# A change to a kernel

A Trainium2 kernel in raw Bass. Each change is traced through the code before it is run; then its result is given, and at the end why.

## The inputs

From the reference program:

~~~python
D_MODEL = 1024
BATCH = 1
SEQ = 512
DEPTH = 1
EPS = 1e-6
NEG = -1e30
A_HEADS = 8
A_KV_HEADS = 2
A_HEAD_DIM = 64
WINDOW = 128
BLOCK = 128
N_BUCKETS = 32
MAX_DISTANCE = 128
B_HEADS = 8
Q_LORA = 384
KV_LORA = 256
NOPE_DIM = 64
ROPE_DIM = 32
V_DIM = 64
ROPE_THETA = 10000.0
A_WIDTH = A_HEADS * A_HEAD_DIM
B_WIDTH = B_HEADS * V_DIM
MIX_WIDTH = A_WIDTH + B_WIDTH
IN_SPLITS = (A_WIDTH, A_KV_HEADS * A_HEAD_DIM, A_KV_HEADS * A_HEAD_DIM, Q_LORA, KV_LORA, ROPE_DIM)
IN_WIDTH = sum(IN_SPLITS)
N_EXPERTS = 16
EXPERT_FF = 1024
CAPACITY_FACTOR = 2
GRID_W = 64
CTX_LEN = 256
N_MIXERS = 2
A_HEADS_2 = 4
A_DK = 128
A_DV = 256
N_DIR = 2
CHUNK = 64
D_FF = 2816
A_PROJ = 2 * A_HEADS_2 * A_DK + A_HEADS_2 * A_DV + D_MODEL + 2 * N_DIR * A_HEADS_2
N_A = sum(1 for i in range(DEPTH) if i % N_MIXERS == 0)
N_B = DEPTH - N_A
_drawn_inputs = setup_inputs
def setup_inputs(seed=0):
    out = dict(first_inputs(seed))
    for name, value in second_inputs(seed + 1).items():
        if name != "x":
            out[name + "_2"] = value
    return out
def setup_inputs(seed=0):
    import zlib
    import numpy as np
    out = dict(_drawn_inputs(seed))
    spreads = {}
    factors = {'a_sink': 8.0,
     'b_mod_2': 3.183,
     'g_mix_2': 3.853,
     'g_ffn_2': 5.35,
     'a_head_gain_2': 8.0,
     'f_b_conv_2': 8.0}
    for name, (base, spread) in spreads.items():
        noise = np.random.default_rng([zlib.crc32(name.encode()), seed]).standard_normal(out[name].shape)
        drawn = base * np.exp(spread * noise) if base else spread * noise
        out[name] = __import__('jax').numpy.asarray(drawn.astype(out[name].dtype))
    for name, factor in factors.items():
        out[name] = (out[name] * factor).astype(out[name].dtype)
    return out
~~~

## The kernel

This version passes the check below. Parts that the changes do not touch are left out, as marked.

~~~python
from contextlib import ExitStack
import math
import numpy as np
import concourse.bass as bass
from concourse import mybir
F32 = mybir.dt.float32
F32R = mybir.dt.float32r
ALU = mybir.AluOpType
ACT = mybir.ActivationFunctionType
AX = mybir.AxisListType
P = 128
S = 512
D = 1024
NT = S // P
KD = D // P
HALF = 512
# ... lines 17 to 22 left out
NEXP, CAP, PAIRS = 16, 64, 8
# ... lines 24 to 35 left out
NCHUNK = 24 * PAIRS
RING = 0
W_IN, W_QB, W_KVB, W_O = 0, 11520, 13824, 16384
XR = 24576
# ... lines 40 to 42 left out
QKV = 43136
SPARE = 51328
WORDS = 53190
SHARED = {
# ... lines 47 to 52 left out
    "act_moe": "x_sil x_aT x_xe_a x_xT_a x_ye_a x_yhi",
    "dve_moe": "x_selcur x_onehot x_GT x_xe_d x_xT_d x_gcol x_act x_ye_d x_ylo x_add",
    "pe_mlstm": "pe_cb pe_Ms pe_Mt pe_Mo pe_yT pe_w2",
    "pe_ffn": "pe_hF pe_up pe_dn",
    "act_stats": "ssq1 rs1s sqBq sqBk st2s sqA sqG rO2 ssq2 rs2s ssq3 rs3s rsAs rsMs ssq4 rs4s ssq5 rs5s",
# ... lines 58 to 61 left out
    "act_proj": "xn_a hT_a hT_h hcT_h phi wg_hi gexp gln kl kc v_a floor osig",
    "act_mlstm": "cnh cb Df Db Mp_a ptM_a ym yT_h w2hi",
    "act_ffn": "cv1 cs gh whi hh",
    "pool_ffn": "hl gl_lo",
    "dve_stats": "rs1e rs1 stA stA_e stA_r stC_e stC_r st2r st2e st2i rO1 rO3 rs2e rs2 rs3e rs3 rsAe rsA rsMe rsM rs4e rs4 rs5e rs5",
    "dve_setup": "csil0 ones cols0 cols cols2 bvec qcols",
    "dve_front": "xT_l wi_l z_d zqk qT_d cT",
# ... lines 69 to 75 stand in the diff
    "dve_proj": "xs hT hT_m plo wg_lo gl gc gabs lf bc cc mm bm Mn cn ql v_d mcol",
    "dve_mlstm": "cnl Mw Mw1 Mw3 Mw2 Mr Mp_d ptM_d yn yT_l w2lo x2m x2",
    "dve_ffn": "xf hF_d hm cv0 cv gm x3m x3 fin wlo",
}
# ... lines 80 to 89 left out
    def inc(self, name, key=0, by=1):
        shared = SEM_OF.get(name, name)
        self.count[shared] = self.count.get(shared, 0) + by
        self.here[name, key] = self.count[shared]
        return self.sem(name), by
    def at(self, name, key=0):
        return self.sem(name), self.value(name, key)
# ... lines 97 to 122 left out
def program(nc, I, out, known):
# ... lines 124 to 128 left out
    with ctx:
        M = Marks(nc, ctx, known)
        inc, at = M.inc, M.at
        base = -(-nc.sbuf_base // 32) * 32
        SB = ctx.enter_context(nc.sbuf_tensor("sb", [P, WORDS], F32))
# ... lines 134 to 138 left out
        R_ACT = place("r_act", QKV + 3072, 5120, F32R)
        R_H = place("r_h", QKV, 6144, F32R)
        RAW = place("raw", 0, 12288, F32)
        CONV = place("conv", SPARE, 3 * S, F32)
        PS = ctx.enter_context(nc.psum_tensor("ps", [P, 8 * HALF], F32))
        def sb(off, *shape):
            n = int(np.prod(shape))
            v = SB[:, off:off + n]
            if len(shape) == 2:
                return v.rearrange("p (a b) -> p a b", a=shape[0])
            if len(shape) == 3:
                return v.rearrange("p (a b c) -> p a b c", a=shape[0], b=shape[1])
            return v
        def view(v, *shape):
            return v.rearrange("p (a b) -> p a b", a=shape[0])
        def bank(b, n=HALF):
# ... lines 155 to 169 left out
        ssq, rs = small(16), small(16)
# ... lines 171 to 202 left out
        x_res = sb(XR, NT, D)
# ... lines 204 to 279 left out
        gfin = sb(QKV + 2048, D)
# ... lines 281 to 287 left out
        def p_raw(n):
            return RAW[:, n % 3 * 2048:(n % 3 + 1) * 2048]
        def p_lo(n):
            return R_LOW[:, n % 3 * 2048:(n % 3 + 1) * 2048]
        def p_hi(n):
            return R_LOW[:, 6144 + n % 3 * 2048:6144 + (n % 3 + 1) * 2048]
# ... lines 294 to 331 left out
        def scatter_bank(i, n):
            return (4, 5, 6, 7, 0, 3, 4, 5)[n] if i == PAIRS - 1 else 4 + n % 2
# ... lines 334 to 336 left out
        def _(pe):
            owner = {}
            turn = [0]
            def claim(b, *freed_by):
                for m in owner.get(b, ()):
                    pe.wait_ge(*at(*m))
                owner[b] = freed_by
                return b
# ... lines 345 to 368 left out
            def keep_busy(b, count):
                for _ in range(count):
                    pe.matmul(bank(b), ident, x_res[:, 0, 0:HALF], start=True, stop=True)
# ... lines 372 to 603 left out
            for t in range(NT):
# ... lines 605 to 610 left out
                if t == 1:
                    claim(7, ("lgm", 0))
# ... lines 613 to 621 left out
            keep_busy(x, 1)
# ... lines 623 to 626 left out
            def gather(i):
                pe.wait_ge(*at("x_onehot", i))
                for hf in range(2):
                    claim(6 + hf, ("x_xe_" + "da"[hf], i))
# ... lines 631 to 638 left out
                claim(5, ("x_gcol", i))
# ... lines 640 to 642 left out
            def turn_xe(i):
                pe.wait_ge(*at("x_xe_d", i))
                pe.wait_ge(*at("x_xe_a", i))
                for j in range(2):
                    claim(6 + j, ("x_xT_" + "da"[j], i))
# ... lines 648 to 651 left out
            def turn_act(i, e):
                claim(3, ("x_aT", (i, e)))
                pe.wait_ge(*at("x_act", (i, e)))
                for fb in range(4):
                    c, odd = divmod(fb, 2)
                    tr = pe.transpose(bank(3)[:, fb * P:(fb + 1) * P], act[:, 256 * c + odd:256 * (c + 1):2], ident)
                tr.then_inc(*inc("x_pe_aT", (i, e)))
            def scatter(i, n):
                t, hf = divmod(n, 2)
                if n == 0:
                    pe.wait_ge(*at("x_GT", i))
                if n < 2:
                    pe.wait_ge(*at("x_yhi", (i, n)))
                    pe.wait_ge(*at("x_ylo", (i, n)))
                b = claim(scatter_bank(i, n), ("x_add", (i, n)))
                pe.matmul(bank(b), GT[:, t * P:(t + 1) * P], yehi[:, hf * HALF:(hf + 1) * HALF], start=True, stop=False)
                pe.matmul(bank(b), GT[:, t * P:(t + 1) * P], yelo[:, hf * HALF:(hf + 1) * HALF],
                          start=False, stop=True).then_inc(*inc("x_pe_sc", (i, n)))
            def weights(i, n, b, lhsT, adds=None):
                for ch in range(4):
                    c = 24 * i + 4 * n + ch
# ... lines 673 to 688 left out
            for i in range(PAIRS):
                pe.wait_ge(*at("x_xT_d", i))
                pe.wait_ge(*at("x_xT_a", i))
                weights(i, 0, claim(0, ("x_sil", (i, 0))), tokens(0))
                weights(i, 1, claim(1, ("x_act", (i, 0))), tokens(0), adds=0)
                weights(i, 2, claim(2, ("x_sil", (i, 1))), tokens(1), adds=4)
                turn_act(i, 0)
                claim(4, ("x_GT", i))
                pe.wait_ge(*at("x_selcur", i))
                pe.matmul(bank(4), selcur, posr, start=True, stop=True).then_inc(*inc("x_pe_posb", i))
                weights(i, 3, claim(0, ("x_act", (i, 1))), tokens(1))
                if i + 1 < PAIRS:
                    gather(i + 1)
                pe.wait_ge(*at("x_aT", (i, 0)))
                weights(i, 4, claim(1, ("x_ye_a", (i, 0)), ("x_ye_d", (i, 0))), hidden(0))
                turn_act(i, 1)
                if i + 1 < PAIRS:
# ... lines 706 to 714 stand in the diff
            con = hcT_hi, hcT_lo, CTXN
            def gate_rows(hi, lo, n, name, rounded, rests):
                x = nb(name, (name, 0))
# ... lines 718 to 735 left out
            gate_rows(*lat, "gl", "hT_h", ("hT_l", "hT_m"))
            def m_bcast(h, d):
                claim(6, ("cb", (h, d)))
                claim(7, ("cb", (h, d)))
                row = ident_r[:, 32 * d + h:32 * d + h + 1].broadcast_to([36, P])
                for part in (cn_hi, cn_lo):
                    pe.matmul(PS[:, 6 * HALF + 256:7 * HALF], row, part[:, 0:CTXN], start=(part is cn_hi), stop=(part is cn_lo))
                for part in (cn_hi, cn_lo):
# ... lines 744 to 750 stand in the diff
                        if m_ == 0 and name == "kc":
                            gate_rows(*con, "gc", "hcT_h", ("hcT_l", "hcT_l"))
                        for h in (2 * j, 2 * j + 1):
                            c = slice(h % 2 * P, (h % 2 + 1) * P)
# ... lines 755 to 758 left out
                    continue
                for tt in range(NCT if (kind, j) in (("v", 0), ("v", 1)) else 0, 6 if kind == "v" else NT):
                    x = nb((kind, j, tt), ("v_" + "da"[tt % 2], (j, tt)) if kind == "v" else ("osig", (j, tt)))
                    (hi, lo, n), t = (lat, tt) if kind == "o" else (con, tt) if tt < 2 else (lat, tt - 2)
                    for k in range(KD):
                        c = slice(t * P, (t + 1) * P)
# ... lines 765 to 778 left out
            def m_scores(u):
                h, n = divmod(u, 4)
                b = 2 * (u % 2)
                claim(b, ("Mw", u))
                claim(b + 1, ("Mw", u))
                pe.matmul(PS[:, b * HALF + 256:(b + 1) * HALF], qTm[:, h, n * P:(n + 1) * P], kTm[:, h, 0:CTXN], start=True, stop=True)
                pe.matmul(bank(b + 1), qTm[:, h, n * P:(n + 1) * P], kTm[:, h, CTXN:ALLN], start=True, stop=True).then_inc(*inc("pe_Ms", u))
            def m_values(u):
                h = u // 4
                x = 6 + u % 2
                claim(x, ("ym", u))
# ... lines 790 to 803 left out
            for u in range(16):
# ... lines 805 to 809 left out
                claim(4, ("ptM_a", u))
                claim(5, ("ptM_d", u))
# ... lines 812 to 916 left out
        def _(eng):
# ... lines 918 to 968 left out
            for t in range(NT):
# ... lines 970 to 985 left out
                act_(junk[:, 640:672], zr[:, t, 768:800], ACT.Square, scale=ROPE ** -0.5,
                     accum_out=st[:, t, 12:13]).then_inc(*inc("zsqC", t))
# ... lines 988 to 1001 left out
            def a_exp(b):
                eng.wait_ge(*at("negA", b))
                for i in range(4):
                    x = 4 * b + i
                    t_ = pA[:, 4 * (b % 2) + i, 0:a_width(b)]
                    act_(t_, t_, ACT.Exp, bias=negA[:, x:x + 1], accum_out=sumA[:, x:x + 1]).then_inc(*inc("Ae", (b, i)))
# ... lines 1008 to 1010 left out
            for b in range(8):
# ... lines 1012 to 1023 left out
                act_(sqA[:, n % 2, 2 * g:2 * g + 2, :], bank(bank_of["Ao", b], 256).rearrange("p (a q) -> p a q", a=2),
                     ACT.Square).then_inc(*inc("sqA", b))
# ... lines 1026 to 1033 left out
            for t in range(NT):
                s_ = sqB[t % 2]
# ... lines 1036 to 1041 left out
                act_(s_[:, 0:768], qb[:, t, :], ACT.Square).then_inc(*inc("sqBq", t))
# ... lines 1043 to 1048 left out
                act_(s_[:, 768:1280].rearrange("p (h w) -> p h w", w=NOPE),
                     kb[:, t, :].rearrange("p (h w) -> p h w", w=BW)[:, :, 0:NOPE], ACT.Square).then_inc(*inc("sqBk", t))
                eng.wait_ge(*at("st2e", t))
                act_(st2[:, :, t, :], st2[:, :, t, :], ACT.Sqrt).then_inc(*inc("st2s", t))
# ... lines 1053 to 1059 left out
            def b_exp(u):
# ... lines 1061 to 1063 left out
                act_(pB[u % 4], bank(bank_of["Bs", u]), ACT.Exp, bias=negB[:, u:u + 1],
                     accum_out=sumB[:, u:u + 1]).then_inc(*inc("Be", u))
            def b_out(g):
# ... lines 1067 to 1069 left out
                act_(sqG[:, g % 2, :] if g >= 2 else sumO[:, 1, 256 * g:256 * g + 256], bank(bank_of["Bo", g], 256),
                     ACT.Square).then_inc(*inc("sqG", g))
# ... lines 1072 to 1095 left out
            act_(rO, rO, ACT.Sqrt).then_inc(*inc("rO2"))
# ... lines 1097 to 1102 left out
            for t in range(NT):
# ... lines 1104 to 1111 left out
                if t == 1:
                    eng.wait_ge(*at("rsce"))
                    act_(rs[:, 12:14], rs[:, 12:14], ACT.Sqrt).then_inc(*inc("rscs"))
                for hf in range(2):
                    eng.wait_ge(*at("x1", (t, 1, hf)))
                    act_(junk2[:, hf * HALF:(hf + 1) * HALF], x_res[:, t, hf * HALF:(hf + 1) * HALF], ACT.Square,
                         accum_out=ssq[:, 4 + 2 * t + hf:5 + 2 * t + hf]).then_inc(*inc("ssq2", (t, hf)))
                eng.wait_ge(*at("rs2e", t))
                act_(rs[:, 4 + t:5 + t], rs[:, 4 + t:5 + t], ACT.Sqrt).then_inc(*inc("rs2s", t))
                if t == 0:
                    eng.wait_ge(*at("xc_in"))
                    for tt in range(NCT):
                        if tt:
                            eng.wait_ge(*at("ssqc", tt - 1))
                        act_(sb(SLOT_AT[7], D), xc[tt], ACT.Square, accum_out=ssq[:, 12 + tt:13 + tt]).then_inc(*inc("ssqc", tt))
                if t == 1:
                    eng.wait_ge(*at("rsc"))
                    for tt in range(NCT):
                        copy(xc[tt], xc[tt], scale=rs[:, 12 + tt:13 + tt]).then_inc(*inc("xc", tt))
# ... lines 1131 to 1150 left out
            for i in range(PAIRS):
# ... lines 1152 to 1157 left out
                copy(actT[0], bank(3).rearrange("p (k q) -> p k q", k=4)).then_inc(*inc("x_aT", (i, 0)))
                if i + 1 < PAIRS:
                    x_rows(i + 1)
                eng.wait_ge(*at("x_pe_aT", (i, 1)))
                copy(actT[1], bank(3).rearrange("p (k q) -> p k q", k=4)).then_inc(*inc("x_aT", (i, 1)))
                y_rows(i, 0)
                if i + 1 < PAIRS:
# ... lines 1165 to 1167 left out
                for hf, done in enumerate(("x_ye_a", "x_ye_d")):
                    s_ = slice(hf * HALF, (hf + 1) * HALF)
                    eng.wait_ge(*at(done, (i, 1)))
                    copy(yehi[:, s_], ye[:, s_], scale=gcol[:, i % 2:i % 2 + 1]).then_inc(*inc("x_yhi", (i, hf)))
            def round_proj(n):
                eng.wait_ge(*at(f"proj{n % 3}", n))
                if n >= 3:
# ... lines 1175 to 1180 stand in the diff
                    eng.wait_ge(*at("ssq3", t - 1))
                act_(sb(T16, D), x_res[:, t, :], ACT.Square, accum_out=ssq[:, 8 + t:9 + t]).then_inc(*inc("ssq3", t))
            def root(t):
                eng.wait_ge(*at("rs3e", t))
                act_(rs[:, 8 + t:9 + t], rs[:, 8 + t:9 + t], ACT.Sqrt).then_inc(*inc("rs3s", t))
# ... lines 1186 to 1189 left out
            squares(3)
            root(2)
            root(3)
# ... lines 1193 to 1199 stand in the diff
            for k in range(KD):
                if k % 4 == 1:
                    eng.wait_ge(*at("pe_hT", k))
# ... lines 1203 to 1207 left out
            round_proj(1)
# ... lines 1209 to 1232 left out
            for n, (kind, j) in enumerate(PROJ):
                if n + 2 < len(PROJ):
                    round_proj(n + 2)
# ... lines 1236 to 1295 left out
            def round_w2(i, half):
                eng.wait_ge(*at(f"w2_in{i}"))
                c = slice(half * 2048, (half + 1) * 2048)
                copy(wo2_hi[i][:, c], wo2_raw[i][:, c]).then_inc(*inc("w2hi", (i, half)))
            eng.wait_ge(*at("rsAe"))
            act_(rsv[:, :, 0:3], rsv[:, :, 0:3], ACT.Sqrt).then_inc(*inc("rsAs"))
# ... lines 1302 to 1307 left out
            act_(rsv[:, :, 3:4], rsv[:, :, 3:4], ACT.Sqrt).then_inc(*inc("rsMs"))
# ... lines 1309 to 1313 left out
            def round_piece(q):
# ... lines 1315 to 1318 left out
                for half in range(2):
                    if PIECES[q] == ("down", 5) and half:
                        continue
# ... lines 1322 to 1325 left out
            for t in range(NT):
                eng.wait_ge(*at("x2", (1, t)))
                act_(sb(Z + 4096, D), x_res[:, t, :], ACT.Square, accum_out=ssq[:, t:t + 1]).then_inc(*inc("ssq4", t))
                eng.wait_ge(*at("rs4e", t))
                act_(rs[:, t:t + 1], rs[:, t:t + 1], ACT.Sqrt).then_inc(*inc("rs4s", t))
# ... lines 1331 to 1333 left out
            for q, (kind, j) in enumerate(PIECES):
# ... lines 1335 to 1338 left out
                for f in (2 * j, 2 * j + 1) if kind == "up" else ():
                    if f == GROUP:
                        eng.wait_ge(*at("x3", (0, 3, 1)))
# ... lines 1342 to 1344 left out
                    copy(conv[:, f % 3, :], bank(bank_of["gate", f]), scale=col2[:, C_CONV + NF + f:C_CONV + NF + f + 1],
                         bias=col2[:, C_BCONV + f:C_BCONV + f + 1]).then_inc(*inc("cv1", f))
                    eng.wait_ge(*at("cv", f))
                    act_(conv[:, f % 3, :], conv[:, f % 3, :], ACT.Silu).then_inc(*inc("cs", f))
# ... lines 1349 to 1354 stand in the diff
                eng.wait_ge(*at("rs5e", t))
                act_(rs[:, 8 + t:9 + t], rs[:, 8 + t:9 + t], ACT.Sqrt).then_inc(*inc("rs5s", t))
        @block.vector
        def _(eng):
            ve = nc.vector
            def mean_eps(o, i_, n):
                return ve.tensor_scalar(o, i_, 1.0 / n, EPS, ALU.mult, ALU.add)
# ... lines 1362 to 1366 left out
            def x_rest(half, ks):
                for k in ks:
                    eng.wait_ge(*at("xT_h", (half, k | 1)))
                    c = slice(half * 256, (half + 1) * 256)
                    ve.scalar_tensor_tensor(xT_lo[k][:, c], bank(4 * half + k // 2)[:, (k % 2) * 256:(k % 2 + 1) * 256],
                                            col1[:, C_LN1 + k:C_LN1 + k + 1], xT_hi[k][:, c].bitcast(F32),
                                            ALU.mult, ALU.subtract).then_inc(*inc("xT_l", (half, k)))
            def w_rest(k):
                eng.wait_ge(*at("wi_h", k))
                ve.tensor_tensor(w_in_lo[:, k, :], w_in[:, k, :], w_in_hi[:, k, :].bitcast(F32), ALU.subtract).then_inc(*inc("wi_l", k))
# ... lines 1377 to 1380 left out
            for k in range(1, KD):
                w_rest(k)
                if k == 3:
# ... lines 1384 to 1386 left out
                    ve.tensor_tensor(bvec[0:AH, :], bank(6)[0:AH, :], outside[0:AH, :], ALU.add).then_inc(*inc("bvec"))
            eng.wait_ge(*at("ssq1", 3))
            mean_eps(rs[:, 0:4], ssq[:, 0:4], D).then_inc(*inc("rs1e"))
            eng.wait_ge(*at("rs1s"))
            ve.reciprocal(rs[:, 0:4], rs[:, 0:4]).then_inc(*inc("rs1"))
            eng.wait_ge(*at("rs1"))
            for t in range(NT):
# ... lines 1394 to 1407 left out
                ve.tensor_scalar(zqk[:, t, 0:ZCH], bank(bank_of["z", t, 0], ZCH), rs[:, t:t + 1], None, ALU.mult).then_inc(*inc("z_d", (t, 0)))
                eng.wait_ge(*at("zsqA", t))
                ve.tensor_reduce(st[:, t, 0:10], zsq[:, t, :].rearrange("p (h d) -> p h d", d=AD), AX.X, ALU.add).then_inc(*inc("stA", t))
                eng.wait_ge(*at("stA", t))
                ve.tensor_scalar(st[:, t, 0:10], st[:, t, 0:10], EPS, None, ALU.add).then_inc(*inc("stA_e", t))
                eng.wait_ge(*at("stA_s", t))
                ve.reciprocal(st[:, t, 0:10], st[:, t, 0:10]).then_inc(*inc("stA_r", t))
# ... lines 1415 to 1418 left out
                ve.tensor_scalar(zr[:, t, 2 * ZCH - QKW:ZR], bank(bank_of["z", t, 2], ZCH), rs[:, t:t + 1], None, ALU.mult).then_inc(*inc("z_d", (t, 2)))
                eng.wait_ge(*at("zsqC", t))
                ve.tensor_scalar(st[:, t, 10:13], st[:, t, 10:13], EPS, None, ALU.add).then_inc(*inc("stC_e", t))
                eng.wait_ge(*at("stC_s", t))
                ve.reciprocal(st[:, t, 10:13], st[:, t, 10:13]).then_inc(*inc("stC_r", t))
# ... lines 1424 to 1432 left out
            def a_soft1(b):
# ... lines 1434 to 1448 left out
                ve.tensor_tensor(esA[:, x], sink[:, 4 * g:4 * g + 4], negA[:, x], ALU.add).then_inc(*inc("esA0", b))
            def sum_a(n):
                eng.wait_ge(*at("sqA", 2 * n + 1))
                ve.tensor_reduce(sumO[:, 0, n * P:(n + 1) * P], sqA[:, n % 2, :, :].rearrange("p k q -> p q k"), AX.X,
                                 ALU.add).then_inc(*inc("sumA", n))
            eng.wait_ge(*at("bias_in"))
            a_soft1(0)
            for b in range(8):
# ... lines 1457 to 1461 left out
                ve.tensor_tensor(esA[:, x], esA[:, x], sumA[:, x], ALU.add).then_inc(*inc("Aden", b))
                eng.wait_ge(*at("Aden", b))
                ve.reciprocal(esA[:, x], esA[:, x]).then_inc(*inc("Arec", b))
# ... lines 1465 to 1478 left out
            for t in range(NT):
                s_ = sqB[t % 2]
# ... lines 1481 to 1491 left out
                ve.tensor_reduce(st2[:, 1, t, :], s_[:, 768:1280].rearrange("p (h w) -> p h w", w=NOPE), AX.X, ALU.add).then_inc(*inc("st2r", t))
                eng.wait_ge(*at("st2r", t))
                mean_eps(st2[:, 0:2, t, :], st2[:, 0:2, t, :], NOPE)
                mean_eps(st2[:, 2, t, :], st2[:, 2, t, :], ROPE).then_inc(*inc("st2e", t))
                eng.wait_ge(*at("st2s", t))
                ve.reciprocal(st2[:, :, t, :], st2[:, :, t, :]).then_inc(*inc("st2i", t))
# ... lines 1498 to 1517 left out
            def b_rest(h):
                for j, (name, col) in enumerate((("q", qcolB[0:BW, :]), ("k", col2[0:BW, C_BKN:C_BKN + 1]))):
                    eng.wait_ge(*at(name + "h", h))
                    x = bank_of["bT", h, j]
                    ve.scalar_tensor_tensor(qkT_lo[h % 4][j], PS[0:BW, x * HALF:(x + 1) * HALF], col,
                                            qkT_hi[h % 4][j].bitcast(F32), ALU.mult, ALU.subtract).then_inc(*inc(name + "l_b", h))
# ... lines 1524 to 1536 left out
            for u in range(32):
                eng.wait_ge(*at("Be", u))
                ve.reciprocal(sumB[:, u:u + 1], sumB[:, u:u + 1]).then_inc(*inc("Brec", u))
# ... lines 1540 to 1549 left out
                if u == 7:
                    eng.wait_ge(*at("pe_on", 0))
                    mean_eps(rO[:, 0:4], bank(7, 4), HALF).then_inc(*inc("rO1", 0))
# ... lines 1553 to 1555 left out
            mean_eps(rO[:, 4:8], bank(7, 4), HALF).then_inc(*inc("rO1", 1))
            eng.wait_ge(*at("rO2"))
            ve.reciprocal(rO, rO).then_inc(*inc("rO3"))
# ... lines 1559 to 1566 left out
            def h2_rest(t):
                eng.wait_ge(*at("pe_h2T", (t, 1)))
                eng.wait_ge(*at("h2hi", t))
                ve.tensor_tensor(h2lo[t][:, :], h2[:, t, :], h2hi[t][:, :].bitcast(F32), ALU.subtract).then_inc(*inc("h2lo", t))
            for t in range(NT):
                c = slice(4 + t, 5 + t)
                for part in range(2):
                    for hf in range(2):
# ... lines 1575 to 1578 left out
                        ve.scalar_tensor_tensor(o, bank(bank_of["wo", t, part, hf]), rO[:, 4 * part + t:4 * part + t + 1], o,
                                                ALU.mult, ALU.add).then_inc(*inc("x1", (t, part, hf)))
                        if part and hf == 0:
                            eng.wait_ge(*at("ssq2", (t, 0)))
                            mean_eps(rs[:, c], ssq[:, 4 + 2 * t:5 + 2 * t], D).then_inc(*inc("rs2h", t))
# ... lines 1584 to 1586 left out
                    if t == 1 and not part:
                        eng.wait_ge(*at("ssqc", NCT - 1))
                        mean_eps(rs[:, 12:14], ssq[:, 12:14], D).then_inc(*inc("rsce"))
                    if t == 1 and part:
                        eng.wait_ge(*at("rscs"))
                        ve.reciprocal(rs[:, 12:14], rs[:, 12:14]).then_inc(*inc("rsc"))
                eng.wait_ge(*at("rs2h", t))
                eng.wait_ge(*at("ssq2", (t, 1)))
                ve.scalar_tensor_tensor(rs[:, c], ssq[:, 5 + 2 * t:6 + 2 * t], 1.0 / D, rs[:, c], ALU.mult, ALU.add).then_inc(*inc("rs2e", t))
                eng.wait_ge(*at("rs2s", t))
                ve.reciprocal(rs[:, c], rs[:, c]).then_inc(*inc("rs2", t))
                eng.wait_ge(*at("rs2", t))
                for hf in range(2):
                    s_ = slice(hf * HALF, (hf + 1) * HALF)
                    ve.scalar_tensor_tensor(h2[:, t, s_], x_res[:, t, s_], rs[:, c], g2row[:, s_], ALU.mult, ALU.mult).then_inc(*inc("h2", (t, hf)))
# ... lines 1602 to 1606 left out
            ve.tensor_tensor(tmp64, lgt, sm4[:, 0:4].unsqueeze(2).broadcast_to([P, NT, 16]), ALU.subtract).then_inc(*inc("lgm"))
            eng.wait_ge(*at("lge"))
            ve.tensor_reduce(sm4[:, 4:8], tmp64, AX.X, ALU.add).then_inc(*inc("lgs"))
            eng.wait_ge(*at("lgs"))
            ve.reciprocal(sm4[:, 4:8], sm4[:, 4:8]).then_inc(*inc("lgr"))
# ... lines 1612 to 1624 left out
            ve.tensor_tensor_scan(scan16, ones[0:16, 0:1].broadcast_to([16, S]), sel, 0.0, ALU.mult, ALU.add).then_inc(*inc("slots"))
# ... lines 1626 to 1660 left out
            def add_rows(i, n):
                t, hf = divmod(n, 2)
                o = x_res[:, t, hf * HALF:(hf + 1) * HALF]
                eng.wait_ge(*at("x_pe_sc", (i, n)))
                ve.tensor_tensor(o, o, bank(scatter_bank(i, n)), ALU.add).then_inc(*inc("x_add", (i, n)))
# ... lines 1666 to 1668 left out
            for i in range(PAIRS):
# ... lines 1670 to 1678 left out
                if i + 1 < PAIRS:
                    choose(i + 1)
                act_rows(i, 1)
                if i + 1 < PAIRS:
                    x_rows(i + 1)
                y_rows(i, 0)
                if i + 1 < PAIRS:
                    x_cols(i + 1)
                y_rows(i, 1)
                for hf in range(2):
                    s_ = slice(hf * HALF, (hf + 1) * HALF)
                    eng.wait_ge(*at("x_yhi", (i, hf)))
                    ve.scalar_tensor_tensor(yelo[:, s_], ye[:, s_], gcol[:, i % 2:i % 2 + 1], yehi[:, s_].bitcast(F32),
                                            ALU.mult, ALU.subtract).then_inc(*inc("x_ylo", (i, hf)))
            def rest_of_wg():
                eng.wait_ge(*at("wg_hi"))
                ve.tensor_tensor(wg_lo.rearrange("p k (q c) -> p k q c", c=32)[:, :, :, 0:4], wg.rearrange("p k (q c) -> p k q c", c=4),
                                 wg_hi.rearrange("p k (q c) -> p k q c", c=32)[:, :, :, 0:4].bitcast(F32), ALU.subtract).then_inc(*inc("wg_lo"))
            def rs3_mean(t):
                eng.wait_ge(*at("ssq3", t))
                mean_eps(rs[:, 8 + t:9 + t], ssq[:, 8 + t:9 + t], D).then_inc(*inc("rs3e", t))
            def xn_rows(t):
                eng.wait_ge(*at("rs3s", t))
                ve.reciprocal(rs[:, 8 + t:9 + t], rs[:, 8 + t:9 + t]).then_inc(*inc("rs3", t))
                eng.wait_ge(*at("rs3", t))
                n = HALF if t >= 2 else D
                ve.tensor_scalar(xn[:, t, 0:n], x_res[:, t, 0:n], rs[:, 8 + t:9 + t], None, ALU.mult).then_inc(*inc("xs", t))
            def rest_of_proj(n):
                eng.wait_ge(*at("phi", n))
# ... lines 1708 to 1715 stand in the diff
            xn_rows(1)
            rs3_mean(3)
# ... lines 1718 to 1723 stand in the diff
                    ve.tensor_scalar(hT_x[k], bank(bank_of["hT", k]), gs1[:, k:k + 1], mc[:, 0, k:k + 1], ALU.mult, ALU.add).then_inc(*inc("hT", k))
# ... lines 1725 to 1730 stand in the diff
            def add_gate_bias(name, lo, n):
                eng.wait_ge(*at("pe_" + name))
                x = bank_of[name] * HALF
                for q in range(4):
# ... lines 1735 to 1737 left out
                    a = ve.tensor_scalar(dst, src[:, ::-1] if d else src, col2[32 * q:32 * q + 4, C_BG:C_BG + 1], None, ALU.add)
                a.then_inc(*inc(name))
            eng.wait_ge(*at("g0"))
# ... lines 1741 to 1747 left out
            ve.scalar_tensor_tensor(LF, LF, 0.0, TM, ALU.min, ALU.subtract).then_inc(*inc("lf"))
            eng.wait_ge(*at("lf"))
            one_row = ones[0:36, 0:1].broadcast_to([36, ALLN])
            ve.tensor_tensor_scan(BC, one_row, LF, 0.0, ALU.mult, ALU.add).then_inc(*inc("bc"))
            eng.wait_ge(*at("bc"))
            ve.tensor_tensor(CC, IT, BC, ALU.subtract).then_inc(*inc("cc"))
# ... lines 1754 to 1757 left out
            ve.tensor_tensor(BC, BC, TM, ALU.add).then_inc(*inc("bm"))
# ... lines 1759 to 1765 left out
            for n, (kind, j) in enumerate(PROJ):
# ... lines 1767 to 1776 left out
                if (kind, j) == ("v", 3):
# ... lines 1778 to 1783 left out
                    ve.tensor_tensor(cn_lo, cn[0:36, :], cn_hi.bitcast(F32), ALU.subtract).then_inc(*inc("cnl"))
            def m_weights(u):
                h, n = divmod(u, 4)
                b = 2 * (u % 2)
                s_ = PS[:, b * HALF + 256:(b + 2) * HALF]
# ... lines 1789 to 1794 left out
                ve.tensor_tensor_reduce(f[:, 0:L], f[:, 0:L], s_[:, 0:L], 1.0, 0.0, ALU.mult, ALU.add, dM[:, 0:1])
                eng.wait_ge(*at("Db", u))
                ve.tensor_tensor_reduce(w_[:, 0:CTXN], w_[:, 0:CTXN], s_[:, 0:CTXN], 1.0, 0.0, ALU.mult, ALU.add, dM[:, 1:2])
                ve.tensor_tensor_reduce(w_[:, lo:ALLN], w_[:, lo:ALLN], s_[:, lo:ALLN], 1.0, 0.0, ALU.mult, ALU.add, dM[:, 2:3]).then_inc(*inc("Mw", u))
                eng.wait_ge(*at("Mw", u))
                ve.tensor_tensor(dM[:, 1:2], dM[:, 1:2], dM[:, 2:3], ALU.add).then_inc(*inc("Mw1", u))
# ... lines 1801 to 1806 left out
                ve.reciprocal(rM[:, 2 * u:2 * u + 2], rM[:, 2 * u:2 * u + 2]).then_inc(*inc("Mr", u))
            m_weights(0)
            m_weights(1)
            for u in range(16):
                n = u % 4
                m_, w_ = dw[u % 3][:, 0, :], dw[u % 3][:, 1, :]
# ... lines 1813 to 1817 left out
                ve.scalar_tensor_tensor(m_[:, lo:lo + P], w_[:, lo:lo + P], r, m_[:, lo:lo + P], ALU.mult, ALU.add).then_inc(*inc("Mp_d", u))
                if u < 14:
                    m_weights(u + 2)
                if u == 14:
                    eng.wait_ge(*at("ym", 11))
                    ve.tensor_scalar(rsv[:, :, 0:3], ssq.rearrange("p (n h) -> p n h", h=MH)[:, :, 0:3], EPS, None, ALU.add).then_inc(*inc("rsAe"))
# ... lines 1824 to 1827 left out
            def rest_of_w2(i):
                for half in range(2):
                    c = slice(half * 2048, (half + 1) * 2048)
                    eng.wait_ge(*at("w2hi", (i, half)))
                    ve.tensor_tensor(wo2_lo[i][:, c], wo2_raw[i][:, c], wo2_hi[i][:, c].bitcast(F32), ALU.subtract).then_inc(*inc("w2lo", (i, half)))
# ... lines 1833 to 1839 left out
            ve.reciprocal(rsv[:, :, 0:3], rsv[:, :, 0:3]).then_inc(*inc("rsA"))
# ... lines 1841 to 1843 left out
            ve.tensor_scalar(rsv[:, :, 3:4], ssq.rearrange("p (n h) -> p n h", h=MH)[:, :, 3:4], EPS, None, ALU.add).then_inc(*inc("rsMe"))
            eng.wait_ge(*at("rsMs"))
            ve.reciprocal(rsv[:, :, 3:4], rsv[:, :, 3:4]).then_inc(*inc("rsM"))
            eng.wait_ge(*at("rsM"))
            normalise((3,), 1)
            for k in range(KD):
                eng.wait_ge(*at("yT_h", k))
                ve.scalar_tensor_tensor(yT_lo[k], bank(bank_of["yT", k]), col2[:, C_HG + k:C_HG + k + 1], yT_hi[k].bitcast(F32),
                                        ALU.mult, ALU.subtract).then_inc(*inc("yT_l", k))
            rest_of_w2(0)
            rest_of_w2(1)
            def rest_of_piece(q):
                for half in range(2):
                    if PIECES[q] == ("down", 5) and half:
                        continue
                    o = half * 2048
                    eng.wait_ge(*at("whi", (q, half)))
                    ve.tensor_tensor(w_lo(q, o, 2048), w_raw(q, o, 2048), w_hi(q, o, 2048).bitcast(F32), ALU.subtract).then_inc(*inc("wlo", (q, half)))
            rest_of_piece(0)
            def gated_add(src, g, t, hf, name, key):
# ... lines 1864 to 1866 left out
                c = slice(hf * HALF, (hf + 1) * HALF)
                ve.tensor_tensor(conv[:, hf, :], src, ga_b[:, g, c], ALU.mult).then_inc(*inc(name + "m", key))
                eng.wait_ge(*at(name + "m", key))
                return ve.tensor_tensor(x_res[:, t, c], x_res[:, t, c], conv[:, hf, :], ALU.add)
            def row_scale(name, c):
                eng.wait_ge(*at("ssq" + name[2], name_key[0]))
                mean_eps(rs[:, c], ssq[:, c], D).then_inc(*inc(name + "e", name_key[0]))
                eng.wait_ge(*at(name + "s", name_key[0]))
                ve.reciprocal(rs[:, c], rs[:, c]).then_inc(*inc(name, name_key[0]))
# ... lines 1876 to 1879 left out
            for hf in range(2):
                for t in range(NT):
                    eng.wait_ge(*at("pe_w2", (hf, t)))
                    gated_add(bank(bank_of["w2", hf, t]), 0, t, hf, "x2", (hf, t)).then_inc(*inc("x2", (hf, t)))
                    if hf == 1:
                        name_key[0] = t
                        row_scale("rs4", slice(t, t + 1))
                        ve.tensor_scalar(xs[:, t, :], x_res[:, t, :], rs[:, t:t + 1], None, ALU.mult).then_inc(*inc("xf", t))
            eng.wait_ge(*at("x2", (1, 3)))
            for k in range(KD):
                eng.wait_ge(*at("pe_hF", k))
                ve.tensor_scalar(hF_x[k], bank(bank_of["hF", k]), gs2[:, k:k + 1], mc[:, 0, 24 + k:25 + k],
                                 ALU.mult, ALU.add).then_inc(*inc("hF_d", k))
                if k >= 2 and k % 2 == 0:
                    eng.wait_ge(*at("hh", k - 1))
                    ve.tensor_tensor(hF_lo[k - 1], hF_x[k - 1], hF_hi[k - 1].bitcast(F32), ALU.subtract).then_inc(*inc("hm", k - 1))
            eng.wait_ge(*at("hh", KD - 1))
            ve.tensor_tensor(hF_lo[KD - 1], hF_x[KD - 1], hF_hi[KD - 1].bitcast(F32), ALU.subtract).then_inc(*inc("hm", KD - 1))
            for q, (kind, j) in enumerate(PIECES):
                if q + 1 < len(PIECES):
                    rest_of_piece(q + 1)
                for f in (2 * j, 2 * j + 1) if kind == "up" else ():
                    g, c = bank(bank_of["gate", f]), conv[:, f % 3, :]
                    eng.wait_ge(*at("cv1", f))
                    ve.scalar_tensor_tensor(c[:, GRID:S], g[:, 0:S - GRID], col2[:, C_CONV + f:C_CONV + f + 1], c[:, GRID:S],
                                            ALU.mult, ALU.add).then_inc(*inc("cv0", f))
                    eng.wait_ge(*at("cv0", f))
                    ve.scalar_tensor_tensor(c[:, 0:S - GRID], g[:, GRID:S], col2[:, C_CONV + 2 * NF + f:C_CONV + 2 * NF + f + 1],
                                            c[:, 0:S - GRID], ALU.mult, ALU.add).then_inc(*inc("cv", f))
# ... lines 1909 to 1911 left out
                if (kind, j) in (("down", 2), ("down", 5)):
                    group = j // 3
                    if group:
                        eng.wait_ge(*at("gfin_in"))
                    for t in range(NT):
# ... lines 1917 to 1923 stand in the diff
        @block.gpsimd
        def _(eng):
            eng.memset(vrow.rearrange("p a b -> p (a b)"), 1.0).then_inc(*inc("vrow0"))
            eng.wait_ge(*at("vrow0"))
# ... lines 1928 to 1946 left out
            for r, j4, i in GATE_AT:
                row = modrow[32 * j4:32 * j4 + 1, r, :]
                a = eng.tensor_tensor(row, row, bmrow[32 * j4:32 * j4 + 1, r - 1, :], ALU.add)
# ... lines 1950 to 1952 left out
            eng.wait_ge(*at("vc", NCT - 1))
            eng.dma_start(vc_dram, vc.rearrange("p t f -> p (t f)")).then_inc(*inc("vc_out", 0, 16))
            eng.wait_ge(*at("x_used", NCHUNK - 1))
# ... lines 1956 to 1963 stand in the diff
            for k in range(KD):
                eng.wait_ge(*at("hcT_h", k))
                eng.tensor_tensor(hcT_lo[k], hcT_x[k], hcT_hi[k].bitcast(F32), ALU.subtract).then_inc(*inc("hcT_l", k))
            for u in range(16):
# ... lines 1968 to 1979 left out
            for k in range(0, KD, 2):
                eng.wait_ge(*at("hh", k))
                eng.tensor_tensor(hF_lo[k], hF_x[k], hF_hi[k].bitcast(F32), ALU.subtract).then_inc(*inc("hl", k))
            for f in range(NF):
                eng.wait_ge(*at("gh", f))
                eng.tensor_tensor(g_lo(f), conv[:, f % 3, :], g_hi(f).bitcast(F32), ALU.subtract).then_inc(*inc("gl_lo", f))
        @block.sync
        def _(sp):
            sp.dma_start(SB[:, PERS:PERS + P + CAP + 1 + 128], I["const_a"]).then_inc(*inc("const_in", 0, 16))
            xv = I["x"].rearrange("a (t p) d -> p (a t) d", p=P)
            for t in range(NT):
                sp.dma_start(x_res[:, t, :], xv[:, t, :]).then_inc(*inc(f"x_in{t}", 0, 16))
            wv = I["w_in"].rearrange("a (k p) n -> p (a k) n", p=P)
            for j in range(5):
                k = slice(W_PART[j], W_PART[j + 1])
# ... lines 1995 to 2022 left out
            sp.dma_start(x_res, xv).then_inc(*inc("x_again", 0, 16))
# ... lines 2024 to 2072 left out
            for n, (kind, j) in enumerate(PROJ):
# ... lines 2074 to 2078 left out
                sp.dma_start(view(p_raw(n), KD), aw[:, :, lo:lo + 256]).then_inc(*inc(f"proj{n % 3}", n, 16))
# ... lines 2080 to 2091 left out
            sp.wait_ge(*at("ptM_d", 15))
            for g in range(2):
                sp.dma_start(ga_b[:, g, :], gate_dram[g:g + 1, :].broadcast_to([P, D])).then_inc(*inc("ga_in", 0, 16))
            sp.dma_start(gfin, I["g_final_2"].rearrange("(a n) -> a n", a=1).broadcast_to([P, D])).then_inc(*inc("gfin_in", 0, 16))
# ... lines 2096 to 2104 stand in the diff
        "w_kvb", "b_qn_g", "b_qr_g", "b_kn_g", "b_kr_g", "out_a_g", "out_b_g", "w_o", "ln2_g", "w_router", "w_gate",
        "w_up", "w_down", "c_2", "ctx_2", "c_ctx_2", "w_mod_2", "b_mod_2", "g_mix_2", "g_ffn_2", "a_w_in_2",
        "a_b_gate_2", "a_head_gain_2", "a_w_out_2", "f_w_up_2", "f_w_conv_2", "f_b_conv_2", "f_w_down_2", "g_final_2"]
def kernel(**inputs):
# ... lines 2109 to 2120 left out
~~~

## The check

Each version is built for the chip and then run in the instruction-level simulator with its race detector on. The run must end, and the outputs must be finite and agree with the reference within bounds. A version can fail by a data race, a semaphore race, a deadlock, NaN or inf, wrong values, a read of memory that it has not written, or a refusal by the build. The simulator fills memory that was never written with NaN and refuses most reads of bytes that still belong to an earlier tile.

## Change 1, to the kernel above

~~~diff
--- before.py
+++ after.py
@@ -69,7 +69,7 @@
     "dve_window": "As negA esA0 Aden Arec Ap ptA_d sumA",
     "dve_latent": "qb_d kv_d kr0 krr_t krr qkn qrr_t qk mc gcols sumG ql_b kl_b negB Brec Bp",
     "dve_router": "x1 rs2h h2 h2T_d h2lo lgx lgm lgs lgr aff topk sel slots pos posT",
-    "pool_proj": "wg0 g0 plo0 hT_l hcT_l",
+    "pool_proj": "wg0 g0 hT_l hcT_l",
     "dve_ctx": "rsce rsc",
     "act_ctx": "ssqc rscs xc hcT vc",
     "pe_ctx": "pe_hcT pe_vc",
@@ -706,9 +706,10 @@
                     turn_xe(i + 1)
                 pe.wait_ge(*at("x_aT", (i, 1)))
                 weights(i, 5, claim(2, ("x_ye_a", (i, 1)), ("x_ye_d", (i, 1))), hidden(1))
+            claim(3, ("x_aT", (PAIRS - 1, 1)))
+            keep_busy(3, 2)
             for n in range(8):
                 scatter(PAIRS - 1, n)
-            claim(3, ("x_aT", (PAIRS - 1, 1)))
             keep_busy(3, 3)
             turn[0] = 0
             lat = hT_hi, hT_lo, S
@@ -744,7 +745,7 @@
                     mm = pe.matmul(bank(7), row, part[:, CTXN:ALLN], start=(part is cn_hi), stop=(part is cn_lo))
                 mm.then_inc(*inc("pe_cb", (h, d)))
             for m_, (kind, j) in enumerate(PROJ):
-                pe.wait_ge(*(at("plo", m_) if m_ else at("plo0")))
+                pe.wait_ge(*at("plo", m_))
                 w_h, w_l = view(p_hi(m_), KD), view(p_lo(m_), KD)
                 if kind in "kq":
                     for (hi, lo, n), name in ((lat, kind + "l"), (con, "kc"))[0:2 if kind == "k" else 1]:
@@ -1175,6 +1176,7 @@
                     eng.wait_ge(*at(*proj_end(n - 3)))
                 copy(p_hi(n), p_raw(n)).then_inc(*inc("phi", n))
             act_(rs[:, 15:16], ones[:, 0:1], ACT.Sqrt)
+            round_proj(0)
             def squares(t):
                 eng.wait_ge(*at("x_add", (PAIRS - 1, 2 * t + 1)))
                 if t:
@@ -1193,7 +1195,6 @@
             for t in (2, 3):
                 eng.wait_ge(*at("rs3", t))
                 copy(xn[:, t, HALF:D], x_res[:, t, HALF:D], scale=rs[:, 8 + t:9 + t]).then_inc(*inc("xn_a", t))
-            round_proj(0)
             eng.wait_ge(*at("wg_in"))
             eng.wait_ge(*at("wg0"))
             copy(wg_hi.rearrange("p k (q c) -> p k q c", c=32)[:, :, :, 0:4], wg.rearrange("p k (q c) -> p k q c", c=4)).then_inc(*inc("wg_hi"))
@@ -1349,6 +1350,14 @@
                     eng.wait_ge(*at("gm", f))
                     copy(g_hi(f), conv[:, f % 3, :]).then_inc(*inc("gh", f))
             for t in range(NT):
+                if t == NT - 1:
+                    eng.wait_ge(*at("x3", (1, t, 0)))
+                    act_(sb(QKV + 6144, HALF), x_res[:, t, 0:HALF], ACT.Square, accum_out=ssq[:, 12:13]).then_inc(*inc("ssq5", "half"))
+                    eng.wait_ge(*at("x3", (1, t, 1)))
+                    act_(sb(QKV + 6144 + HALF, HALF), x_res[:, t, HALF:D], ACT.Square, accum_out=ssq[:, 13:14]).then_inc(*inc("ssq5", t))
+                    eng.wait_ge(*at("rs5e", t))
+                    act_(rs[:, 8 + t:9 + t], rs[:, 8 + t:9 + t], ACT.Sqrt).then_inc(*inc("rs5s", t))
+                    continue
                 eng.wait_ge(*at("x3", (1, t, 1)))
                 act_(sb(QKV + 6144, D), x_res[:, t, :], ACT.Square,
                      accum_out=ssq[:, 8 + t:9 + t]).then_inc(*inc("ssq5", t))
@@ -1708,8 +1717,7 @@
                 ve.tensor_tensor(p_lo(n), p_raw(n), p_hi(n).bitcast(F32), ALU.subtract).then_inc(*inc("plo", n))
             for n in range(8):
                 add_rows(PAIRS - 1, n)
-                if n == 5:
-                    rs3_mean(0)
+            rs3_mean(0)
             rs3_mean(1)
             xn_rows(0)
             rs3_mean(2)
@@ -1718,6 +1726,8 @@
             xn_rows(2)
             xn_rows(3)
             rest_of_wg()
+            eng.wait_ge(*at("phi", 0))
+            ve.tensor_tensor(p_lo(0)[:, 0:D], p_raw(0)[:, 0:D], p_hi(0)[:, 0:D].bitcast(F32), ALU.subtract)
             for k in range(KD):
                 if k % 4 != 1:
                     eng.wait_ge(*at("pe_hT", k))
@@ -1725,6 +1735,7 @@
                 if k >= 2 and k % 2 == 0:
                     eng.wait_ge(*at("hT_h", k - 1))
                     ve.tensor_tensor(hT_lo[k - 1], hT_x[k - 1], hT_hi[k - 1].bitcast(F32), ALU.subtract).then_inc(*inc("hT_m", k - 1))
+            ve.tensor_tensor(p_lo(0)[:, D:2 * D], p_raw(0)[:, D:2 * D], p_hi(0)[:, D:2 * D].bitcast(F32), ALU.subtract).then_inc(*inc("plo", 0))
             eng.wait_ge(*at("hT_h", KD - 1))
             ve.tensor_tensor(hT_lo[KD - 1], hT_x[KD - 1], hT_hi[KD - 1].bitcast(F32), ALU.subtract).then_inc(*inc("hT_m", KD - 1))
             IT, LF, TM, BC, CC = (gates[0:36, j, :] for j in range(5))
@@ -1917,7 +1928,20 @@
                         for hf in range(2):
                             eng.wait_ge(*at("pe_dn", (j, t, hf)))
                             gated_add(bank(bank_of["dn", group, t, hf]), 1, t, hf, "x3", (group, t, hf)).then_inc(*inc("x3", (group, t, hf)))
-                        if group:
+                        if group and t == NT - 1:
+                            c = slice(8 + t, 9 + t)
+                            eng.wait_ge(*at("ssq5", "half"))
+                            mean_eps(rs[:, c], ssq[:, 12:13], D).then_inc(*inc("rs5e", "half"))
+                            eng.wait_ge(*at("rs5e", "half"))
+                            eng.wait_ge(*at("ssq5", t))
+                            ve.scalar_tensor_tensor(rs[:, c], ssq[:, 13:14], 1.0 / D, rs[:, c], ALU.mult, ALU.add).then_inc(*inc("rs5e", t))
+                            eng.wait_ge(*at("rs5s", t))
+                            ve.reciprocal(rs[:, c], rs[:, c]).then_inc(*inc("rs5", t))
+                            eng.wait_ge(*at("rs5", t))
+                            for hf in range(2):
+                                s_ = slice(hf * HALF, (hf + 1) * HALF)
+                                ve.scalar_tensor_tensor(x_res[:, t, s_], x_res[:, t, s_], rs[:, c], gfin[:, s_], ALU.mult, ALU.mult).then_inc(*inc("fin", (t, hf)))
+                        elif group:
                             name_key[0] = t
                             row_scale("rs5", slice(8 + t, 9 + t))
                             ve.scalar_tensor_tensor(x_res[:, t, :], x_res[:, t, :], rs[:, 8 + t:9 + t], gfin, ALU.mult, ALU.mult).then_inc(*inc("fin", t))
@@ -1956,8 +1980,6 @@
             eng.memset(R_MID[:, 4096:4096 + 2 * D].bitcast(F32), 0.0).then_inc(*inc("wg0"))
             eng.memset(gates[0:36, 0:2, :], 0.0)
             eng.memset(Mn[0:36, :, :], 0.0).then_inc(*inc("g0"))
-            eng.wait_ge(*at("phi", 0))
-            eng.tensor_tensor(p_lo(0), p_raw(0), p_hi(0).bitcast(F32), ALU.subtract).then_inc(*inc("plo0"))
             for k in range(0, KD, 2):
                 eng.wait_ge(*at("hT_h", k))
                 eng.tensor_tensor(hT_lo[k], hT_x[k], hT_hi[k].bitcast(F32), ALU.subtract).then_inc(*inc("hT_l", k))
@@ -2096,9 +2118,13 @@
             for n in range(9, 8 + len(PIECES)):
                 piece(n)
             ov = out.rearrange("a (t p) d -> p (a t) d", p=P)
-            for t in range(NT):
+            for t in range(NT - 1):
                 sp.wait_ge(*at("fin", t))
                 sp.dma_start(ov[:, t, :], x_res[:, t, :]).then_inc(*inc("out", 0, 16))
+            for hf in range(2):
+                s_ = slice(hf * HALF, (hf + 1) * HALF)
+                sp.wait_ge(*at("fin", (NT - 1, hf)))
+                sp.dma_start(ov[:, NT - 1, s_], x_res[:, NT - 1, s_]).then_inc(*inc("out", 0, 16))
             sp.wait_ge(*at("out"))
         return M.result()
 _INS = ["x", "rel_bias", "ln1_g", "w_in", "a_q_norm_g", "a_k_norm_g", "a_sink", "cq_norm_g", "w_qb", "ckv_norm_g",
~~~

### Trace

1. The hunks, in order.
 a. SHARED: `plo0` leaves the `pool_proj` group.
 b. PE: `claim(3, ("x_aT", (PAIRS - 1, 1)))` moves from after the last eight scatters to before them, with a new `keep_busy(3, 2)`. `keep_busy(3, 3)` stays after the scatters. PSUM bank 3, `x_res[:, 0, 0:512]`.
 c. PE: projection 0 waits `plo` key 0 instead of `plo0`.
 d. ACT: `round_proj(0)` moves ahead of `squares`, writing `p_hi(0)`.
 e. ACT tail: tile 3 is squared in two halves, into `ssq[:, 12:13]` and `ssq[:, 13:14]`.
 f. DVE: `rs3_mean(0)` moves from n == 5 to after the add loop.
 g. DVE: `p_lo(0)` is made in two 1024-column parts around the hT loop; the second increments `plo` 0.
 h. DVE tail: tile 3 gets a two-part mean and two `fin` marks.
 i. Pool: the `phi` 0 wait and the `plo0` subtraction go.
 j. SP: tile 3 is stored in two halves.

2. Hunk b, how `claim` works. It runs `for m in owner.get(b, ()): pe.wait_ge(*at(*m))`, then `owner[b] = freed_by`. So a claim waits for the readers named by the previous claim of that bank, and names its own. `keep_busy` itself waits for nothing: it only issues `pe.matmul(bank(b), ident, x_res[:, 0, 0:HALF], start=True, stop=True)`.

3. Owner of bank 3 around the end of the pairs. `turn_act(7, 1)` leaves `x_aT (7,1)`. The new claim waits for that mark, which ACT posts after its copy out of bank 3, and leaves the same mark. The two early matmuls into bank 3 therefore follow ACT's read. Do they collide with writes of `x_res[:, 0, 0:512]`? The earlier writer is `add_rows(6, 0)`. In pair 6's scatters bank 4 is used by n = 0, 2, 4, 6, and each claim waits for the add of the one before; reusing bank 4 for n = 2 needs `x_add (6,0)`. The next writer, `add_rows(7, 0)`, waits `x_pe_sc (7,0)`, posted by a matmul issued after these two, and the Trainium skill's page on TensorE states that matmuls start and end in program order. The early pair is ordered.

4. The eight scatters by hand, with `scatter_bank(7, n)` = 4, 5, 6, 7, 0, 3, 4, 5.
 - n = 0 to 4: banks 4, 5, 6, 7, 0, whose owners become `x_add (7,0)` to `(7,4)`.
 - n = 5: `claim(3, ("x_add", (7, 5)))` waits `x_aT (7,1)`, which is already met, and leaves `x_add (7,5)` as bank 3's owner. Two matmuls fill bank 3 and post `x_pe_sc (7,5)`.
 - n = 6: bank 4, waits `x_add (7,0)`.
 - n = 7: bank 5, waits `x_add (7,1)`.

5. Then `keep_busy(3, 3)`. In the earlier version the claim directly before it waited on bank 3's owner, `x_add (7,5)`. That claim now stands before the scatters, where bank 3's owner is still `x_aT (7,1)`. Is there another wait for `x_add (7,5)`? Between scatter n = 5 and `keep_busy` the only waits are those of n = 6 and n = 7. The strongest is `x_add (7,1)`. The n < 2 waits on `x_yhi` and `x_ylo` do not apply.

6. The reader is DVE, in `add_rows(7, 5)`: `eng.wait_ge(*at("x_pe_sc", (i, n)))`, then `ve.tensor_tensor(o, o, bank(scatter_bank(i, n)), ALU.add)`, reading all 512 columns of bank 3. DVE takes n = 2, 3, 4 and 5 after the add that PE last waited for. PE needs only the four matmuls of scatters 6 and 7 before the first `keep_busy` matmul with `start=True` writes the same 512 columns. Nothing orders that write after the read. On the likely schedule it lands before DVE reaches n = 5 and destroys the scattered sum; otherwise it overlaps the read in the same bank and quadrants, which the Trainium skill's PSUM page describes as a collision that hardware does not arbitrate. This is a race of PE write against DVE read.

7. Does the other operand of the late `keep_busy` race? It reads `x_res[:, 0, 0:512]`, last written by `add_rows(7, 0)`. Scatter n = 6 waited `x_add (7,0)`, so that read is closed.

8. Hunks a, c, g, i. The `plo` 0 mark is now made by DVE, after both halves: columns 0:1024, then 1024:2048, so the whole of `p_lo(0)` is covered. DVE waits `phi` 0, and ACT posts that after reading `p_raw(0)`, so the DMA into it has landed. PE's `at("plo", m_)` has its writer. Pool loses its only printed `phi` wait, and its next work waits `hT_h` on its own.

9. Hunk d. `round_proj(0)` waits its DMA's mark. Could it now overwrite live MoE bytes in `R_LOW`? The placement lines are left out, so this cannot be decided. As to a cycle, it depends on no result from the `x_add` loop in the printed lines.

10. Hunk f. `squares(0)` waits only `x_add (7,1)`, and DVE reaches `rs3_mean(0)` after all eight adds, so `ssq3` 0 is posted meanwhile. No cycle appears in the printed lines.

11. Hunks e, h, j. ACT waits `x3 (1,3,0)` and squares columns 0:512, while DVE's second `gated_add` writes columns 512:1024: disjoint. `ssq` columns 12 and 13 belonged to context and mLSTM statistics consumed long before. DVE waits `ssq5 "half"` then `ssq5` 3, and posts `rs5e` 3 after combining both; ACT takes the root, then DVE the reciprocal with its own wait before use. SP waits `fin (3,0)` and `fin (3,1)` for the matching halves, and `at("out")` covers the stores. The operands are plain fp32 in SBUF at matching partitions.

12. Weighing. The unordered bank 3 access is independent of schedule as a missing edge, and it lies well before the tail changes. It would also corrupt values, but the race detector should meet it first. The unseen `R_LOW` placement adds only more doubt in the same class. The forecast is a data race between `keep_busy(3, 3)` on PE and `add_rows(7, 5)` on DVE.

Verdict before the run: it fails with a data race (chance of passing: 3 in 100).

### Result

The version failed with a data race.

~~~text
PsumBankConflict: PSUM bank conflict (core 0): DVE READ(ps) and the earlier PE WRITE(ps) both use PSUM bank 3, partitions 0-31, and nothing orders them: the earlier instruction is PE instruction #2436 and engine DVE is only synchronized with PE instructions through #2429.
Prior Instruction I-3597 :  PE Matmult out=[dt.float32@ps_set+1536:[[4096, 128], [1, 512]]] in=[dt.float32@sb_set+24576:[[53190, 128], [1, 512]], dt.float32@sb_set+28672:[[53190, 128], [1, 128]]] start_tensor_calc=True stop_tensor_calc=True tile_size=(128, 128) tile_position=(0, 0) 
Current Instruction I-10264 : DVE TensorTensor wait:S[pe_moe]>=318 out=[dt.float32@sb_set+27136:[[53190, 128], [1, 512]]] in=[dt.float32@sb_set+27136:[[53190, 128], [1, 512]], dt.float32@ps_set+1536:[[4096, 128], [1, 512]]] op=AluOpType.add  update:S[dve_moe]++1
~~~

## Trying a fix

Step 6 found this fault. PE #2436 is the last matmul of `keep_busy(3, 3)`, writing bank 3 (`ps` + 1536). I-10264 is `add_rows(7, 5)`: 27136 is 24576 + 2560, tile 2, second half. Its wait reaches only #2429. The late group needs its own claim back.

~~~diff
--- before.py
+++ after.py
@@ -711,4 +711,5 @@
             for n in range(8):
                 scatter(PAIRS - 1, n)
+            claim(3, ("x_aT", (PAIRS - 1, 1)))
             keep_busy(3, 3)
             turn[0] = 0
~~~

Scatter 5 leaves `x_add (7,5)` as the owner of bank 3, so the added claim makes PE wait for that add before overwriting the bank. DVE needs nothing later from PE to post it, so no cycle arises, and later claims see the same owner as in the passing version. The early pair keeps its own claim. What remains is a hidden fault, chiefly the earlier write of `p_hi(0)` in `R_LOW`, whose placement is not printed. Passing is more likely than not. Chance of passing: 82 in 100.

The patched version passed the check.

The pass confirms that the late group lacked its own claim on bank 3. The patch cures the fault. It makes PE wait for the `x_add (7,5)` read, giving up only that unordered overlap, and keeps the early pair. The early `p_hi(0)` write was not tested alone, and the patched version was not run on a chip.

## Why change 1 failed

The rule is in the code: `claim` makes PE wait for the marks left by that bank's previous claim, and `keep_busy` waits for nothing. Before the change, the claim directly ahead of the late group supplied the wait for the add that reads bank 3.

A chip could be harmed too: the code lets a `start=True` write replace unread sums, and the Trainium skill's PSUM page says overlapping accesses collide without arbitration.

The trace in hindsight. The forecast was right. Steps 5 and 6 decided it, and both hold. The result confirms the missing edge; it does not settle step 6's likely schedule beyond the PE write coming earlier in the reported run. Step 9 left the `R_LOW` placement open on left-out lines, and step 10's claim that `ssq3` 0 is posted meanwhile rests partly on left-out calls. The patched version keeps both hunks, and its pass in the simulator shows no fault there.

To carry over. When a claim that guards a PSUM bank is moved, follow that bank's owner through every use between the old and new places, and check that each unguarded write after it still waits for the last reader.
